# A change to a kernel

A Trainium2 kernel in Tile. Each change is traced through the code before it is run; then its result is given, and at the end why.

## The inputs

From the reference program:

~~~python
D_MODEL = 1024
BATCH = 1
SEQ = 512
DEPTH = 1
GLA_HEADS = 4
GLA_DK = 128
GLA_DV = 256
GLA_KEY = GLA_HEADS * GLA_DK
GLA_VAL = GLA_HEADS * GLA_DV
GLA_GATE_RANK = 16
GLA_GATE_NORM = 16.0
GLA_CHUNK = 64
SSM_INNER = 2 * D_MODEL
SSM_HEADDIM = 64
SSM_HEADS = SSM_INNER // SSM_HEADDIM
SSM_GROUPS = 4
SSM_HPG = SSM_HEADS // SSM_GROUPS
SSM_STATE = 128
SSM_CONV = 4
SSM_CHUNK = 128
SSM_BC = SSM_GROUPS * SSM_STATE
SSM_XBC = SSM_INNER + 2 * SSM_BC
FFN_HIDDEN = 2816
FFN_CONV = 3
PLE_DIM = 256
EPS = 1e-6
IN_SPLITS = (GLA_KEY, GLA_KEY, GLA_VAL, GLA_VAL, GLA_GATE_RANK,
             SSM_INNER, SSM_XBC, SSM_HEADS, D_MODEL, D_MODEL)
IN_WIDTH = sum(IN_SPLITS)
kernel_name = "hybrid_gla_ssd_gated_merge_block"
_first_inputs = setup_inputs
_narrow_inputs = setup_inputs
~~~

## The kernel

This version passes the check below. Parts that the changes do not touch are left out, as marked.

~~~python
from contextlib import ExitStack
import concourse.bass as bass
import concourse.tile as tile
from concourse import mybir
from concourse.masks import make_identity
from concourse._compat import with_exitstack
F32 = mybir.dt.float32
R = mybir.dt.float32r
AF = mybir.ActivationFunctionType
ALU = mybir.AluOpType
PSUM = bass.MemoryType.PSUM
P = 128
T = 512
NT = 4
D = 1024
KD = 8
EPS = 1e-6
GH = 4
GDV = 256
SG = 4
HPG = 8
FH = 2816
KF = FH // P
OFF_Q, OFF_K, OFF_V, OFF_G, OFF_ALR = 0, 512, 1024, 2048, 3072
OFF_Z = 3088
OFF_X = OFF_Z + 2048
OFF_DT = OFF_X + 3072
OFF_GA = OFF_DT + 32
OFF_GB = OFF_GA + 1024
def f32(ap):
    return ap.bitcast(F32)
@with_exitstack
def tile_hybrid_block(
    ctx: ExitStack,
    tc: tile.TileContext,
    x,
    p,
    mixer_norm,
    w_in,
    w_gla_gate,
    b_gla_gate,
    gla_norm,
    w_ssm_conv,
    b_ssm_conv,
    dt_bias,
    a_log,
    d_skip,
    ssm_norm,
    w_branch_a,
    w_branch_b,
    w_out,
    ffn_norm,
    w_ffn_up,
    w_ffn_conv,
    b_ffn_conv,
# ... lines 56 to 61 left out
):
    nc = tc.nc
    V, S, G, TE = nc.vector, nc.scalar, nc.gpsimd, nc.tensor
    cp = ctx.enter_context(tc.tile_pool(name="cp", bufs=1))
    wp = ctx.enter_context(tc.tile_pool(name="wp", bufs=1))
    hp = ctx.enter_context(tc.tile_pool(name="hp", bufs=1))
    pmm = ctx.enter_context(tc.tile_pool(name="pmm", bufs=1, space=PSUM))
    psm = ctx.enter_context(tc.tile_pool(name="psm", bufs=1, space=PSUM))
    def mm_ps(name):
        return pmm.tile([P, T], F32, tag="mm", name=name, bufs=4)
    def sm_ps(name):
        return psm.tile([P, T], F32, tag="sm", name=name, bufs=4)
    ident = cp.tile([P, P], F32, name="ident")
    make_identity(nc, ident)
    neghalf = cp.tile([P, 4], F32, name="neghalf")
    G.memset(neghalf, -0.5)
    cmask = cp.tile([P, P], F32, name="cmask")
    G.memset(cmask, 1.0)
    G.affine_select(
        out=cmask, in_=cmask, pattern=[[1, P]], compare_op=ALU.is_ge, fill=0.0,
        base=0, channel_multiplier=-1,
    )
    gmask = cp.tile([P, P], F32, name="gmask")
    G.memset(gmask, 1.0)
    G.affine_select(
        out=gmask, in_=gmask, pattern=[[1, P]], compare_op=ALU.is_ge, fill=0.0,
        base=0, channel_multiplier=-1,
    )
    G.memset(gmask[:64, 64:], 0.0)
    sel64 = cp.tile([64, 32], R, name="sel64")
    V.tensor_copy(sel64[0:32, :], ident[0:32, 0:32])
    V.tensor_copy(sel64[32:64, :], ident[32:64, 32:64])
    identr = cp.tile([P, P], R, name="identr")
    V.tensor_copy(identr, ident)
    far = cp.tile([P, P], F32, name="far")
    G.memset(far, 2.0**100)
    G.affine_select(
        out=far, in_=far, pattern=[[-1, P]], compare_op=ALU.is_ge, fill=0.0,
        base=-1, channel_multiplier=1,
    )
    farr = cp.tile([P, P], R, name="farr")
    V.tensor_copy(farr, far)
    def small(name, src, shape):
        t = cp.tile(shape, F32, name=name)
        G.dma_start(t, src)
        return t
    dtb = small("dtb", dt_bias, [32, 1])
    alog = small("alog", a_log, [32, 1])
    cw = small("cw", w_ssm_conv, [P, 24, 4])
    cb = small("cb", b_ssm_conv, [P, 24])
    ssn = small("ssn", ssm_norm, [P, 16])
    dsk = small("dsk", d_skip.to_broadcast([P, 32]), [P, 32])
    bga = small("bga", b_gla_gate, [P, GH])
    gln = small("gln", gla_norm, [P, 2])
    fw = small("fw", w_ffn_conv, [P, KF, 3])
    fb = small("fb", b_ffn_conv, [P, KF])
    wgt = cp.tile([48, 512], F32, name="wgt")
    G.dma_start(wgt[32:48, :], w_gla_gate)
    def gain_bc(name, src):
        t = cp.tile([P, D], F32, tag="gain", name=name, bufs=1)
        G.dma_start(t, src.to_broadcast([P, D]))
        return t
    nuid = [0]
    def uid():
        nuid[0] += 1
        return nuid[0]
    def wload(parts, kt, ncols):
        raw = wp.tile([P, kt, ncols], F32, tag="raw", name=f"raw{uid()}", bufs=2)
        c = 0
        for src in parts:
            n = src.shape[1]
            nc.sync.dma_start(
                raw[:, :, c : c + n], src.rearrange("(k p) n -> p k n", p=P)
            )
            c += n
        return raw
    def wsplit(raw, a, b, bufs=4):
        u = uid()
        hi = wp.tile([P, a, b], R, tag="whi", name=f"whi{u}", bufs=bufs)
        lo = wp.tile([P, a, b], R, tag="wlo", name=f"wlo{u}", bufs=bufs)
        S.copy(hi, raw)
        V.tensor_tensor(lo, raw, f32(hi), op=ALU.subtract)
        return hi, lo
    def mm3(ps, lh, ll, rh, rl, first, last):
        TE.matmul(ps, lhsT=lh, rhs=rh, start=first, stop=False)
        TE.matmul(ps, lhsT=lh, rhs=rl, start=False, stop=False)
        TE.matmul(ps, lhsT=ll, rhs=rh, start=False, stop=last)
    def proj_a(srcs, act, nk, emit, k0=0):
        ah, al = act
        i = 0
        while i < len(srcs):
            n = min(len(srcs) - i, 1024 // (nk * P) * 2)
            with tc.high_priority():
                raw = wload(srcs[i : i + n], nk, n * P)
            per = 1024 // (nk * P)
            for s in range(0, n, per):
                with tc.high_priority():
                    hi, lo = wsplit(raw[:, :, s * P : (s + per) * P], nk, per * P)
                for j in range(per):
                    ps = mm_ps(f"pa{uid()}")
                    for k in range(nk):
                        mm3(
                            ps,
                            hi[:, k, j * P : (j + 1) * P],
                            lo[:, k, j * P : (j + 1) * P],
                            ah[:, k0 + k, :],
                            al[:, k0 + k, :],
                            k == 0,
                            k == nk - 1,
                        )
                    emit(i + s + j, ps)
            i += n
    def proj_b(src, act, nk, emit):
        ah, al = act
        pss = [mm_ps(f"pb{uid()}") for _ in range(NT)]
        for k0 in range(0, nk, 4):
            n = min(4, nk - k0)
            with tc.high_priority():
                raw = wload([src[k0 * P : (k0 + n) * P, :]], n, 512)
            for k1 in range(0, n, 2):
                with tc.high_priority():
                    hi, lo = wsplit(raw[:, k1 : k1 + 2, :], 2, 512)
                for t in range(NT):
                    for kk in range(2):
                        k = k0 + k1 + kk
                        tok = slice(t * P, (t + 1) * P)
                        a, b = ah[:, k, tok], al[:, k, tok]
                        first, last = k == 0, k == nk - 1
                        TE.matmul(pss[t], lhsT=a, rhs=hi[:, kk, :], start=first, stop=False)
                        TE.matmul(pss[t], lhsT=a, rhs=lo[:, kk, :], start=False, stop=False)
                        TE.matmul(pss[t], lhsT=b, rhs=hi[:, kk, :], start=False, stop=last)
        for t in range(NT):
            emit(t, pss[t])
    def rsqrt_mean(dst, ssq, inv, n):
        G.tensor_scalar(out=dst, in0=ssq, scalar1=inv, scalar2=EPS, op0=ALU.mult, op1=ALU.add)
        G.tensor_tensor(dst, dst, neghalf[:, :n], op=ALU.pow)
    def norm_tile(pool, xt, gain, name):
        xn = pool.tile([P, D], F32, tag="xn", name=name, bufs=2)
        ss = cp.tile([P, 1], F32, tag="ss", name=name + "s", bufs=4)
        rs = cp.tile([P, 1], F32, tag="rs", name=name + "r", bufs=4)
        S.activation(xn, xt, AF.Square, accum_out=ss)
        rsqrt_mean(rs, ss, 1.0 / D, 1)
        V.scalar_tensor_tensor(out=xn, in0=xt, scalar=rs, in1=gain, op0=ALU.mult, op1=ALU.mult)
        return xn
    def transpose_split(xn, dst, t, name):
        dh, dl = dst
        tok = slice(t * P, (t + 1) * P)
        for h in range(2):
            ps = sm_ps(f"{name}{h}")
            for k in range(4):
                kk = 4 * h + k
                TE.transpose(ps[:, k * P : (k + 1) * P], xn[:, kk * P : (kk + 1) * P], ident)
            pv = ps.rearrange("p (k t) -> p k t", k=4)
            S.copy(dh[:, 4 * h : 4 * h + 4, tok], pv)
            V.tensor_tensor(
                dl[:, 4 * h : 4 * h + 4, tok], pv, f32(dh[:, 4 * h : 4 * h + 4, tok]), op=ALU.subtract
            )
    def new_hT(name):
        return (
            hp.tile([P, KD, T], R, tag="hTh", name=name + "h"),
            hp.tile([P, KD, T], R, tag="hTl", name=name + "l"),
        )
    hT = new_hT("h1")
    g1 = gain_bc("g1", mixer_norm)
    with tc.tile_pool(name="xin", bufs=1, reuse_waits="tile") as xin:
        for t in range(NT):
            xt = xin.tile([P, D], F32, tag="xt", name=f"xt{t}", bufs=4)
            nc.sync.dma_start(xt, x[t * P : (t + 1) * P, :])
            transpose_split(norm_tile(xin, xt, g1, f"xn{t}"), hT, t, f"xT{t}")
    mx = ctx.enter_context(ExitStack())
    ap_ = mx.enter_context(tc.tile_pool(name="accp", bufs=1, reuse_waits="tile"))
    accb = ap_.tile([P, KD, T], F32, name="accb")
    dx = ExitStack()
    dts = dx.enter_context(tc.tile_pool(name="dts", bufs=1, side="right"))
    alr = dts.tile([48, T], F32, name="alr")
    qt = dts.tile([P, NT, P], F32, name="qt")
    ncsT = dts.tile([64, T], R, name="ncsT")
    cdb = dts.tile([P, NT, 32], F32, name="cdb")
    with tc.tile_pool(name="dtp", bufs=1, reuse_waits="tile") as dtp:
        raw = wload([w_in[:, OFF_DT : OFF_DT + 32], w_in[:, OFF_ALR : OFF_ALR + 16]], KD, 48)
        dhi, dlo = wsplit(raw, KD, 48)
        ps = mm_ps("psdt")
        for k in range(KD):
            mm3(ps[:48, :], dhi[:, k, :], dlo[:, k, :], hT[0][:, k, :], hT[1][:, k, :], k == 0, k == KD - 1)
        S.copy(alr[32:48, :], ps[32:48, :])
        def tl(name):
            return dtp.tile([32, T], F32, name=name)
        xr, ab, s1, s2, qq = tl("dt_x"), tl("dt_ab"), tl("dt_s1"), tl("dt_s2"), tl("dt_q")
        Q = dtp.tile([P, T], F32, name="dt_Q")
        smask = dtp.tile([32, T], F32, name="smask")
        G.memset(smask, 1.0)
        G.memset(smask.rearrange("p (c l) -> p c l", c=NT)[:, :, 0:1], 0.0)
        ae = dtp.tile([32, 1], F32, name="ae")
        S.activation(ae, alog, AF.Exp)
        V.tensor_scalar(out=xr, in0=ps[:32, :], scalar1=dtb, scalar2=None, op0=ALU.add)
        V.scalar_tensor_tensor(out=ab, in0=xr, scalar=-1.0, in1=xr, op0=ALU.mult, op1=ALU.max)
        S.activation(ab, ab, AF.Exp, scale=-1.0)
        V.tensor_scalar(out=s1, in0=ab, scalar1=2.0, scalar2=None, op0=ALU.add)
        V.reciprocal(s1, s1)
        V.tensor_tensor(s1, ab, s1, op=ALU.mult)
        V.tensor_tensor(s2, s1, s1, op=ALU.mult)
        V.tensor_scalar(out=qq, in0=s2, scalar1=1.0 / 15.0, scalar2=None, op0=ALU.mult)
        for k in range(6, 0, -1):
            V.scalar_tensor_tensor(
                out=qq, in0=qq, scalar=1.0 / (2 * k + 1), in1=s2, op0=ALU.add, op1=ALU.mult
            )
        V.scalar_tensor_tensor(out=qq, in0=qq, scalar=1.0, in1=s1, op0=ALU.add, op1=ALU.mult)
        V.tensor_scalar(out=xr, in0=xr, scalar1=0.0, scalar2=None, op0=ALU.max)
        V.scalar_tensor_tensor(out=xr, in0=qq, scalar=2.0, in1=xr, op0=ALU.mult, op1=ALU.add)
        S.copy(Q[0:32, :], xr)
        V.tensor_scalar(out=s1, in0=xr, scalar1=ae, scalar2=None, op0=ALU.mult)
        V.tensor_tensor_scan(out=s2, data0=smask, data1=s1, initial=0.0, op0=ALU.mult, op1=ALU.add)
# ... lines 274 to 278 left out
        s2v = s2.rearrange("p (c l) -> p c l", c=NT)
        V.tensor_tensor(
            s1.rearrange("p (c l) -> p c l", c=NT), s2v, s2v[:, :, P - 1 : P].to_broadcast([32, NT, P]),
            op=ALU.subtract,
        )
        S.activation(s1, s1, AF.Exp)
        V.tensor_tensor(qq, s1, xr, op=ALU.mult)
        S.copy(Q[96:128, :], qq)
        ps = sm_ps("psq")
        for c in range(NT):
            TE.transpose(ps[:, c * P : (c + 1) * P], Q[:, c * P : (c + 1) * P], ident)
        V.tensor_copy(qt, ps.rearrange("p (c q) -> p c q", c=NT))
        ps = sm_ps("pscd")
        TE.matmul(
            ps[:, : NT * 32], lhsT=ident[:, P - 1 : P].to_broadcast([P, P]), rhs=qt[:, :, 64:96],
            start=True, stop=True,
        )
        V.tensor_copy(cdb, ps[:, : NT * 32].rearrange("p (c h) -> p c h", c=NT))
    sx = ExitStack()
    sp = sx.enter_context(tc.tile_pool(name="sp", bufs=1, reuse_waits="tile"))
    def heads(ap, c0, g):
        return qt[:, c0, ap + 8 * g : ap + 8 * g + 8].unsqueeze(2).to_broadcast([P, 8, 64])
    def h8(ap):
        return ap.rearrange("p (j d) -> p j d", j=8)
    st = {}
    def ssd_proj(g):
        Xg = sp.tile([P, NT, 512], F32, tag="Xg", name=f"Xg{g}", bufs=2)
        BT = sp.tile([P, T], F32, tag="BT", name=f"BT{g}", bufs=2)
        CT = sp.tile([P, T], F32, tag="CT", name=f"CT{g}", bufs=2)
        st[g] = dict(X=Xg, BT=BT, CT=CT)
        tiles = [16 + g, 20 + g] + [4 * g + i for i in range(4)]
        def emit(i, ps):
            ct = tiles[i]
            acc = sp.tile([P, T], F32, tag="acc", name=f"acc{ct}", bufs=2)
            S.activation(acc, ps, AF.Identity, scale=cw[:, ct, 3:4], bias=cb[:, ct : ct + 1])
            for s in (1, 2, 3):
                V.scalar_tensor_tensor(
                    out=acc[:, s:], in0=ps[:, : T - s], scalar=cw[:, ct, 3 - s : 4 - s], in1=acc[:, s:],
                    op0=ALU.mult, op1=ALU.add,
                )
            if i == 0:
                S.activation(BT, acc, AF.Silu)
            elif i == 1:
                S.activation(CT, acc, AF.Silu)
            else:
                S.activation(acc, acc, AF.Silu)
                pt = sm_ps(f"xt_{ct}")
                for c in range(NT):
                    TE.transpose(pt[:, c * P : (c + 1) * P], acc[:, c * P : (c + 1) * P], ident)
                S.copy(Xg[:, :, (i - 2) * P : (i - 1) * P], pt.rearrange("p (c d) -> p c d", c=NT))
        proj_a(
            [w_in[:, OFF_X + ct * P : OFF_X + (ct + 1) * P] for ct in tiles], hT, KD, emit
        )
    def ssd_z(g):
        sz = sp.tile([P, NT, 512], F32, tag="sz", name=f"sz{g}", bufs=1)
        st[g]["sz"] = sz
        proj_b(
            w_in[:, OFF_Z + 512 * g : OFF_Z + 512 * (g + 1)], hT, KD,
            lambda t, ps: S.activation(sz[:, t, :], ps, AF.Silu),
        )
    def ssd_core(g):
        Xg, BT, CT = st[g]["X"], st[g]["BT"], st[g]["CT"]
        ps = sm_ps(f"bt{g}")
        for c in range(NT):
            TE.transpose(ps[:, c * P : (c + 1) * P], BT[:, c * P : (c + 1) * P], ident)
        Bt = sp.tile([P, NT, P], F32, tag="Bt", name=f"Btok{g}", bufs=1)
        S.copy(Bt, ps.rearrange("p (c n) -> p c n", c=NT))
        ps = sm_ps(f"sc{g}")
        for c in range(NT):
            cc = slice(c * P, (c + 1) * P)
            TE.matmul(ps[:, cc], lhsT=BT[:, cc], rhs=CT[:, cc], start=True, stop=True)
        sc = sp.tile([P, NT, P], F32, tag="sc", name=f"scm{g}", bufs=1)
        V.tensor_tensor(
            sc, ps.rearrange("p (c l) -> p c l", c=NT), cmask.unsqueeze(1).to_broadcast([P, NT, P]), op=ALU.mult
        )
        state = None
        for c2 in range(2):
            L = sp.tile([P, 2, HPG, P], F32, tag="L", name=f"L{g}_{c2}", bufs=2)
            for j in range(HPG):
                h = 8 * g + j
                pb = sm_ps(f"bc{h}_{c2}")
                TE.matmul(
                    pb[:, :256], lhsT=sel64[:, h : h + 1].to_broadcast([64, P]),
                    rhs=ncsT[:, c2 * 256 : c2 * 256 + 256], start=True, stop=False,
                )
                TE.matmul(
                    pb[:, :256], lhsT=identr, rhs=farr.unsqueeze(1).to_broadcast([P, 2, P]), start=False, stop=True,
                )
                for ci in range(2):
                    S.activation(
                        L[:, ci, j, :], pb[:, ci * P : (ci + 1) * P], AF.Exp, scale=-1.0,
                        bias=qt[:, 2 * c2 + ci, 32 + h : 33 + h],
                    )
            for ci in range(2):
                c = 2 * c2 + ci
                cc = slice(c * P, (c + 1) * P)
                xdt = sp.tile([P, 512], F32, tag="xdt", name=f"xdt{g}_{c}", bufs=2)
                V.tensor_tensor(h8(xdt), h8(Xg[:, c, :]), heads(0, c, g), op=ALU.mult)
                V.tensor_tensor(
                    L[:, ci], L[:, ci], sc[:, c : c + 1, :].to_broadcast([P, HPG, P]), op=ALU.mult
                )
                po = None
                if c > 0:
                    po = sm_ps(f"yo{g}_{c}")
                    TE.matmul(po, lhsT=CT[:, cc], rhs=state, start=True, stop=True)
                py = sm_ps(f"yd{g}_{c}")
                for j in range(HPG):
                    TE.matmul(
                        py[:, j * 64 : (j + 1) * 64], lhsT=L[:, ci, j, :], rhs=xdt[:, j * 64 : (j + 1) * 64],
                        start=True, stop=True,
                    )
                if c < NT - 1:
                    xdc = sp.tile([P, 512], F32, tag="xdc", name=f"xdc{g}_{c}", bufs=2)
                    G.tensor_tensor(h8(xdc), h8(Xg[:, c, :]), heads(96, c, g), op=ALU.mult)
                    pst = sm_ps(f"st{g}_{c}")
                    TE.matmul(pst, lhsT=Bt[:, c, :], rhs=xdc, start=True, stop=True)
                    ns = sp.tile([P, 512], F32, tag="S", name=f"S{g}_{c}", bufs=2)
                    if c == 0:
                        S.copy(ns, pst)
                    else:
                        G.tensor_tensor(
                            h8(ns), h8(state),
                            cdb[:, c, 8 * g : 8 * g + 8].unsqueeze(2).to_broadcast([P, 8, 64]), op=ALU.mult,
                        )
                        V.tensor_tensor(ns, ns, pst, op=ALU.add)
                G.tensor_tensor(
                    h8(Xg[:, c, :]), h8(Xg[:, c, :]),
                    dsk[:, 8 * g : 8 * g + 8].unsqueeze(2).to_broadcast([P, 8, 64]), op=ALU.mult,
                )
                V.tensor_tensor(Xg[:, c, :], Xg[:, c, :], py, op=ALU.add)
                if c > 0:
                    yt = sp.tile([P, 512], F32, tag="yt", name=f"yt{g}_{c}", bufs=2)
                    V.tensor_tensor(h8(yt), h8(po), heads(64, c, g), op=ALU.mult)
                    V.tensor_tensor(Xg[:, c, :], Xg[:, c, :], yt, op=ALU.add)
                if c < NT - 1:
                    state = ns
    def ssd_gate(g):
        Xg, sz = st[g]["X"], st[g]["sz"]
        ss = cp.tile([P, 4], F32, tag="ss4", name=f"yss{g}", bufs=2)
        rs = cp.tile([P, 4], F32, tag="rs4", name=f"yrs{g}", bufs=2)
        for c in range(NT):
            V.tensor_tensor(Xg[:, c, :], Xg[:, c, :], sz[:, c, :], op=ALU.mult)
            S.activation(sz[:, c, :], Xg[:, c, :], AF.Square, accum_out=ss[:, c : c + 1])
        rsqrt_mean(rs, ss, 1.0 / 512, 4)
        for c in range(NT):
            V.tensor_scalar(out=Xg[:, c, :], in0=Xg[:, c, :], scalar1=rs[:, c : c + 1], scalar2=None, op0=ALU.mult)
        obh = sp.tile([P, 4, T], R, tag="obh", name=f"obh{g}", bufs=1)
        obl = sp.tile([P, 4, T], R, tag="obl", name=f"obl{g}", bufs=1)
        for k in range(4):
            ps = sm_ps(f"ot{g}_{k}")
            for c in range(NT):
                TE.transpose(ps[:, c * P : (c + 1) * P], Xg[:, c, k * P : (k + 1) * P], ident)
            gcol = ssn[:, 4 * g + k : 4 * g + k + 1]
            S.activation(obh[:, k, :], ps, AF.Copy, scale=gcol)
            V.scalar_tensor_tensor(
                out=obl[:, k, :], in0=ps, scalar=gcol, in1=f32(obh[:, k, :]), op0=ALU.mult, op1=ALU.subtract
            )
        def emit(n, ps):
            if g == 0:
                S.copy(accb[:, n, :], ps)
            else:
                V.tensor_tensor(accb[:, n, :], accb[:, n, :], ps, op=ALU.add)
        proj_a(
            [w_branch_b[512 * g : 512 * (g + 1), n * P : (n + 1) * P] for n in range(KD)],
            (obh, obl), 4, emit,
        )
    ssd_proj(0)
    for g in range(SG):
        ssd_core(g)
        if g + 1 < SG:
            ssd_proj(g + 1)
        ssd_z(g)
        ssd_gate(g)
    sx.close()
    gx = ExitStack()
    oap = gx.enter_context(tc.tile_pool(name="oap", bufs=1, reuse_waits="tile"))
    oah = oap.tile([P, KD, T], R, name="oah")
    oal = oap.tile([P, KD, T], R, name="oal")
    ggx = ExitStack()
    gp = ggx.enter_context(tc.tile_pool(name="gp", bufs=1, reuse_waits="tile"))
    gsm = gp.tile([P, T], F32, name="gsm")
# ... lines 460 to 463 left out
    for h in range(GH):
        ps = sm_ps(f"gg{h}")
        TE.matmul(ps, lhsT=wgt[32:48, h * P : (h + 1) * P], rhs=alr[32:48, :], start=True, stop=True)
        bc = gp.tile([P, T], F32, name=f"bcum{h}")
        e = gp.tile([P, T], F32, tag=f"E{1 + h // 2}", name=f"ge{h}", bufs=2)
        bcol = bga[:, h : h + 1]
        V.tensor_scalar(out=e, in0=ps, scalar1=bcol, scalar2=None, op0=ALU.add)
        V.tensor_scalar(out=bc, in0=e, scalar1=0.0, scalar2=None, op0=ALU.min)
        V.scalar_tensor_tensor(out=e, in0=e, scalar=-1.0, in1=e, op0=ALU.mult, op1=ALU.max)
        S.activation(e, e, AF.Exp, scale=-1.0)
        bcum.append(bc)
        gtmp.append(e)
    for h in range(GH):
        bc, e = bcum[h], gtmp[h]
        S.activation(e, e, AF.Ln, bias=1.0)
        V.tensor_tensor(e, bc, e, op=ALU.subtract)
        V.tensor_tensor_scan(out=bc, data0=gsm, data1=e, initial=0.0, op0=ALU.mult, op1=ALU.add)
    def c64(ap):
        return ap.rearrange("p (c l) -> p c l", c=8)
    def ev(ap, o):
        return ap.rearrange("p (c two l) -> p c two l", c=4, two=2)[:, :, o, :]
    def gla_pair_proj(hp2):
        qk = [None] * 4
        ex = []
        for hh in range(2):
            h = 2 * hp2 + hh
            bc = bcum[h]
            E1 = gp.tile([P, T], F32, tag="E1", name=f"E1_{h}", bufs=2)
            E2 = gp.tile([P, T], F32, tag="E2", name=f"E2_{h}", bufs=2)
            E3 = gp.tile([P, T], F32, tag="E3", name=f"E3_{h}", bufs=2)
# ... lines 494 to 497 left out
            ex.append((E1, E2, E3))
        def emit(i, ps):
            hh = i % 2
            h = 2 * hp2 + hh
            E1, E2, E3 = ex[hh]
            if i < 2:
                V.scalar_tensor_tensor(
                    out=E1, in0=ps, scalar=float(P) ** -0.5, in1=E1, op0=ALU.mult, op1=ALU.mult
                )
            else:
                V.tensor_tensor(E2, ps, E2, op=ALU.mult)
                V.tensor_tensor(E3, ps, E3, op=ALU.mult)
        dec = []
        for hh in range(2):
            h = 2 * hp2 + hh
            dc = gp.tile([P, 8], F32, tag="dc", name=f"dc{h}", bufs=2)
            V.tensor_copy(dc, c64(ex[hh][0])[:, :, 63])
            d2 = gp.tile([P, 4], F32, tag="d2", name=f"d2{h}", bufs=2)
# ... lines 516 to 523 left out
        v = gp.tile([P, NT, 512], F32, tag="v", name=f"v{hp2}", bufs=2)
        sg = gp.tile([P, NT, 512], F32, tag="sg", name=f"sg{hp2}", bufs=1)
# ... lines 526 to 534 left out
    def gla_core(h, ex, dec, v, sg):
# ... lines 536 to 539 left out
        ps = sm_ps(f"att{h}")
# ... lines 541 to 548 left out
        att = gp.tile([P, 4, P], F32, tag="att", name=f"attT{h}", bufs=1)
# ... lines 550 to 553 left out
        qi = gp.tile([P, T], F32, tag="qi", name=f"qi{h}", bufs=1)
        S.copy(ev(qi, 0), ev(qtl, 0))
        V.tensor_tensor(ev(qi, 1), ev(qtl, 1), dv[:, :, 0:1].to_broadcast([P, 4, 64]), op=ALU.mult)
        ks = gp.tile([P, T], F32, tag="ks", name=f"ks{h}", bufs=1)
        S.copy(ev(ks, 1), ev(kpr, 1))
        V.tensor_tensor(ev(ks, 0), ev(kpr, 0), dv[:, :, 1:2].to_broadcast([P, 4, 64]), op=ALU.mult)
        ps = sm_ps(f"kst{h}")
# ... lines 561 to 563 left out
        kt_ = gp.tile([P, 4, P], F32, tag="kst", name=f"kstok{h}", bufs=1)
        S.copy(kt_, ps.rearrange("p (c d) -> p c d", c=4))
        on = gp.tile([P, 4, 256], F32, tag="on", name=f"on{h}", bufs=1)
        state = None
        for p2 in range(2):
            po = sm_ps(f"o{h}_{p2}")
            ss = cp.tile([P, 2], F32, tag="ss2", name=f"oss{h}_{p2}", bufs=2)
            rs = cp.tile([P, 2], F32, tag="rs2", name=f"ors{h}_{p2}", bufs=2)
            for pi in range(2):
# ... lines 573 to 577 left out
                if pp < 3:
                    pu = sm_ps(f"u{h}_{pp}")
                    TE.matmul(pu[:, :256], lhsT=kt_[:, pp, :], rhs=v[:, pp, vc], start=True, stop=True)
                    ns = gp.tile([P, 256], F32, tag="gS", name=f"gS{h}_{pp}", bufs=2)
# ... lines 582 to 615 left out
    mtp = gx.enter_context(tc.tile_pool(name="mtp", bufs=1, reuse_waits="tile"))
    mth = mtp.tile([P, KD, T], R, name="mth")
    mtl = mtp.tile([P, KD, T], R, name="mtl")
    gates = {}
    def gate_pair(n0):
        def emit(i, ps):
            n, ab = n0 + i % 2, i // 2
            s = mtp.tile([P, T], F32, tag=f"sg{ab}", name=f"sgt{ab}_{n}", bufs=4)
            S.activation(s, ps, AF.Sigmoid)
            if ab == 1:
                G.tensor_tensor(s, s, accb[:, n, :], op=ALU.mult)
            gates[ab, n] = s
        proj_a(
            [w_in[:, o + (n0 + i) * P : o + (n0 + i + 1) * P] for o in (OFF_GA, OFF_GB) for i in range(2)],
            hT, KD, emit,
        )
    def branch_pair(n0):
        def emit(i, ps):
            n = n0 + i
            s = gates[0, n]
            V.tensor_tensor(s, s, ps, op=ALU.mult)
            V.tensor_tensor(s, s, gates[1, n], op=ALU.add)
            S.copy(mth[:, n, :], s)
            V.tensor_tensor(mtl[:, n, :], s, f32(mth[:, n, :]), op=ALU.subtract)
        proj_a([w_branch_a[:, (n0 + i) * P : (n0 + i + 1) * P] for i in range(2)], (oah, oal), KD, emit)
# ... lines 641 to 648 left out
    x2p = ctx.enter_context(tc.tile_pool(name="x2p", bufs=1, side="right", reuse_waits="tile"))
    x2 = [x2p.tile([P, D], F32, name=f"x2_{t}") for t in range(NT)]
# ... lines 651 to 653 left out
        cols = slice(h * 512, (h + 1) * 512)
# ... lines 655 to 662 left out
    with tc.tile_pool(name="fn", bufs=1, reuse_waits="tile") as fnp:
# ... lines 664 to 666 left out
    fp = fx.enter_context(tc.tile_pool(name="fp", bufs=1, reuse_waits="tile"))
    gTh = fp.tile([P, KF, T], R, name="gTh")
    gTl = fp.tile([P, KF, T], R, name="gTl")
    acts = {}
    def up_emit_for(n0):
        def emit(i, ps):
            n = n0 + i % 2
            if i < 2:
                acc = fp.tile([P, T], F32, tag="facc", name=f"facc{n}", bufs=3)
                S.activation(acc, ps, AF.Identity, scale=fw[:, n, 2:3], bias=fb[:, n : n + 1])
                for s in (1, 2):
                    V.scalar_tensor_tensor(
                        out=acc[:, s:], in0=ps[:, : T - s], scalar=fw[:, n, 2 - s : 3 - s], in1=acc[:, s:],
                        op0=ALU.mult, op1=ALU.add,
                    )
                S.activation(acc, acc, AF.Gelu_apprx_tanh)
                acts[n] = acc
            else:
                acc = acts[n]
                V.tensor_tensor(acc, acc, ps, op=ALU.mult)
                S.copy(gTh[:, n, :], acc)
                V.tensor_tensor(gTl[:, n, :], acc, f32(gTh[:, n, :]), op=ALU.subtract)
# ... lines 689 to 695 left out
        cols = slice(h * 512, (h + 1) * 512)
# ... lines 697 to 701 left out
    lp = ctx.enter_context(tc.tile_pool(name="lp", bufs=1, reuse_waits="tile"))
    pt = lp.tile([P, NT, 256], F32, name="pt")
    nc.scalar.dma_start(pt, p.rearrange("(t q) d -> q t d", q=P))
    pTh = lp.tile([P, 2, T], R, name="pTh")
    pTl = lp.tile([P, 2, T], R, name="pTl")
    for k in range(2):
        ps = sm_ps(f"pT{k}")
# ... lines 709 to 712 left out
    pj = [lp.tile([P, D], F32, name=f"pj{t}") for t in range(NT)]
# ... lines 714 to 717 left out
    for h in range(2):
        cols = slice(h * 512, (h + 1) * 512)
        proj_b(w_ple_proj[:, cols], (pTh, pTl), 2, lambda t, ps: S.copy(pj[t][:, cols], ps))
    g4 = gain_bc("g4", final_norm)
    for h in range(2):
        cols = slice(h * 512, (h + 1) * 512)
        def emit(t, ps):
            s = lp.tile([P, 512], F32, tag="psig", name=f"psig{h}_{t}", bufs=3)
            S.activation(s, ps, AF.Sigmoid)
            V.tensor_tensor(s, s, pj[t][:, cols], op=ALU.mult)
            V.tensor_tensor(x2[t][:, cols], x2[t][:, cols], s, op=ALU.add)
        proj_b(w_ple_gate[:, cols], h3, KD, emit)
    for t in range(NT):
        o = norm_tile(lp, x2[t], g4, f"on{t}")
        nc.sync.dma_start(out[t * P : (t + 1) * P, :], o)
def _layout(inputs):
    import numpy as np
    a = {k: np.asarray(v) for k, v in inputs.items()}
    cols = lambda v: v.reshape(-1, P).T
    lay = {
        "x": a["x"][0],
        "p": a["p"][0, 0],
        "mixer_norm": a["mixer_norm"],
        "w_in": a["w_in"][0],
        "w_gla_gate": a["w_gla_gate"][0],
        "b_gla_gate": cols(a["b_gla_gate"]),
        "gla_norm": cols(a["gla_norm"]),
        "w_ssm_conv": a["w_ssm_conv"][0].reshape(4, 24, P).transpose(2, 1, 0),
        "b_ssm_conv": cols(a["b_ssm_conv"]),
        "dt_bias": a["dt_bias"].reshape(32, 1),
        "a_log": a["a_log"].reshape(32, 1),
        "d_skip": a["d_skip"],
        "ssm_norm": cols(a["ssm_norm"]),
        "w_branch_a": a["w_branch_a"][0],
        "w_branch_b": a["w_branch_b"][0],
        "w_out": a["w_out"][0],
        "ffn_norm": a["ffn_norm"],
        "w_ffn_up": a["w_ffn_up"][0],
        "w_ffn_conv": a["w_ffn_conv"][0].reshape(3, KF, P).transpose(2, 1, 0),
        "b_ffn_conv": cols(a["b_ffn_conv"]),
# ... lines 758 to 760 left out
        "w_ple_proj": a["w_ple_proj"][0],
        "final_norm": a["final_norm"].reshape(1, -1),
    }
    return {k: np.ascontiguousarray(v) for k, v in lay.items()}
def kernel(**inputs):
    import numpy as _np
    import concourse.bacc as _bacc
    from concourse.bass_utils import run_bass_kernel_spmd as _run
    nc = _bacc.Bacc("TRN2", target_bir_lowering=False, num_devices=1)
    arrays, args = {}, []
    for name, a in _layout(inputs).items():
        arrays[f"in_{name}_dram"] = a
        args.append(
            nc.dram_tensor(f"in_{name}_dram", a.shape, mybir.dt.from_np(a.dtype), kind="ExternalInput").ap()
        )
    args.append(nc.dram_tensor("out_0_dram", (T, D), F32, kind="ExternalOutput").ap())
# ... lines 777 to 781 left out
~~~

## The check

Each version is built for the chip and then run in the instruction-level simulator with its race detector on. The run must end, and the outputs must be finite and agree with the reference within bounds. A version can fail by a data race, a semaphore race, a deadlock, NaN or inf, wrong values, a read of memory that it has not written, or a refusal by the build. The simulator fills memory that was never written with NaN and refuses most reads of bytes that still belong to an earlier tile. Tile gives a tile its slot at its first write; tiles of one tag take their slots in the order in which the code first writes them, while other ready work may be reordered; a deadlock over slots is found when the kernel is built. The race detector takes semaphore waits and drains, with what follows from them, as order. Queue order serves between TensorE's matmuls and transposes, except in the row-tile case below; on another engine it does not order a compute instruction's write after an earlier compute instruction's read, whatever the distance. It also counts as data races, when nothing orders them, two engines on one PSUM bank and 32-partition quadrant, reads included; two matmuls from different row tiles of one tiling mode into one bank and quadrant; and two Pool instructions in which different Q7 cores both read or both write the same 16 partitions, the cores being counted from each operand's start partition. A wait on an engine's compute instruction covers its earlier compute instructions. Most reads of SBUF or PSUM bytes last written under another tensor's name are refused, padding included.

## Change 1, to the kernel above

~~~diff
--- before.py
+++ after.py
@@ -38,21 +38,13 @@
     mixer_norm,
     w_in,
     w_gla_gate,
-    b_gla_gate,
-    gla_norm,
-    w_ssm_conv,
-    b_ssm_conv,
-    dt_bias,
-    a_log,
     d_skip,
-    ssm_norm,
+    params,
     w_branch_a,
     w_branch_b,
     w_out,
     ffn_norm,
     w_ffn_up,
-    w_ffn_conv,
-    b_ffn_conv,
     w_ffn_down,
     ple_norm,
     w_ple_gate,
@@ -91,35 +83,38 @@
     sel64 = cp.tile([64, 32], R, name="sel64")
     V.tensor_copy(sel64[0:32, :], ident[0:32, 0:32])
     V.tensor_copy(sel64[32:64, :], ident[32:64, 32:64])
-    identr = cp.tile([P, P], R, name="identr")
-    V.tensor_copy(identr, ident)
-    far = cp.tile([P, P], F32, name="far")
-    G.memset(far, 2.0**100)
-    G.affine_select(
-        out=far, in_=far, pattern=[[-1, P]], compare_op=ALU.is_ge, fill=0.0,
-        base=-1, channel_multiplier=1,
-    )
-    farr = cp.tile([P, P], R, name="farr")
-    V.tensor_copy(farr, far)
-    def small(name, src, shape):
-        t = cp.tile(shape, F32, name=name)
-        G.dma_start(t, src)
-        return t
-    dtb = small("dtb", dt_bias, [32, 1])
-    alog = small("alog", a_log, [32, 1])
-    cw = small("cw", w_ssm_conv, [P, 24, 4])
-    cb = small("cb", b_ssm_conv, [P, 24])
-    ssn = small("ssn", ssm_norm, [P, 16])
-    dsk = small("dsk", d_skip.to_broadcast([P, 32]), [P, 32])
-    bga = small("bga", b_gla_gate, [P, GH])
-    gln = small("gln", gla_norm, [P, 2])
-    fw = small("fw", w_ffn_conv, [P, KF, 3])
-    fb = small("fb", b_ffn_conv, [P, KF])
+    sel = cp.tile([P, 2, HPG, P], R, name="sel")
+    with tc.tile_pool(name="ktmp", bufs=1, reuse_waits="tile") as kt_p:
+        pick = kt_p.tile([P, 2, P], F32, name="pick")
+        G.memset(pick, 0.0)
+        for v in range(2):
+            G.affine_select(
+                out=pick[:, v, :], in_=pick[:, v, :], pattern=[[1, P]], compare_op=ALU.not_equal, fill=1.0,
+                base=64 - 64 * v, channel_multiplier=-1,
+            )
+        G.memset(pick[64:65, 0, :64], 0.0)
+        G.memset(pick[64:65, 0, 64:], 1.0)
+        G.memset(pick[64:65, 1, :], 0.0)
+        V.tensor_copy(sel[64:], pick[64:].unsqueeze(2).to_broadcast([64, 2, HPG, P]))
+    prm = cp.tile([P, 232], F32, name="prm")
+    dsk = cp.tile([P, 32], F32, name="dsk")
     wgt = cp.tile([48, 512], F32, name="wgt")
-    G.dma_start(wgt[32:48, :], w_gla_gate)
+    def load_params():
+        nc.sync.dma_start(prm, params)
+        nc.sync.dma_start(dsk, d_skip.to_broadcast([P, 32]))
+        nc.sync.dma_start(wgt[32:48, :], w_gla_gate)
+    cw = prm[:, 0:96].rearrange("p (n k) -> p n k", k=4)
+    cb = prm[:, 96:120]
+    ssn = prm[:, 120:136]
+    bga = prm[:, 136:140]
+    gln = prm[:, 140:142]
+    fw = prm[:, 142:208].rearrange("p (n k) -> p n k", k=3)
+    fb = prm[:, 208:230]
+    dtb = prm[:32, 230:231]
+    alog = prm[:32, 231:232]
     def gain_bc(name, src):
         t = cp.tile([P, D], F32, tag="gain", name=name, bufs=1)
-        G.dma_start(t, src.to_broadcast([P, D]))
+        nc.sync.dma_start(t, src.to_broadcast([P, D]))
         return t
     nuid = [0]
     def uid():
@@ -222,12 +217,17 @@
             hp.tile([P, KD, T], R, tag="hTl", name=name + "l"),
         )
     hT = new_hT("h1")
-    g1 = gain_bc("g1", mixer_norm)
     with tc.tile_pool(name="xin", bufs=1, reuse_waits="tile") as xin:
+        xts = []
         for t in range(NT):
             xt = xin.tile([P, D], F32, tag="xt", name=f"xt{t}", bufs=4)
             nc.sync.dma_start(xt, x[t * P : (t + 1) * P, :])
-            transpose_split(norm_tile(xin, xt, g1, f"xn{t}"), hT, t, f"xT{t}")
+            if t == 0:
+                g1 = gain_bc("g1", mixer_norm)
+            xts.append(xt)
+        for t in range(NT):
+            transpose_split(norm_tile(xin, xts[t], g1, f"xn{t}"), hT, t, f"xT{t}")
+    load_params()
     mx = ctx.enter_context(ExitStack())
     ap_ = mx.enter_context(tc.tile_pool(name="accp", bufs=1, reuse_waits="tile"))
     accb = ap_.tile([P, KD, T], F32, name="accb")
@@ -235,65 +235,8 @@
     dts = dx.enter_context(tc.tile_pool(name="dts", bufs=1, side="right"))
     alr = dts.tile([48, T], F32, name="alr")
     qt = dts.tile([P, NT, P], F32, name="qt")
-    ncsT = dts.tile([64, T], R, name="ncsT")
+    ncsT = dts.tile([P, T], R, name="ncsT")
     cdb = dts.tile([P, NT, 32], F32, name="cdb")
-    with tc.tile_pool(name="dtp", bufs=1, reuse_waits="tile") as dtp:
-        raw = wload([w_in[:, OFF_DT : OFF_DT + 32], w_in[:, OFF_ALR : OFF_ALR + 16]], KD, 48)
-        dhi, dlo = wsplit(raw, KD, 48)
-        ps = mm_ps("psdt")
-        for k in range(KD):
-            mm3(ps[:48, :], dhi[:, k, :], dlo[:, k, :], hT[0][:, k, :], hT[1][:, k, :], k == 0, k == KD - 1)
-        S.copy(alr[32:48, :], ps[32:48, :])
-        def tl(name):
-            return dtp.tile([32, T], F32, name=name)
-        xr, ab, s1, s2, qq = tl("dt_x"), tl("dt_ab"), tl("dt_s1"), tl("dt_s2"), tl("dt_q")
-        Q = dtp.tile([P, T], F32, name="dt_Q")
-        smask = dtp.tile([32, T], F32, name="smask")
-        G.memset(smask, 1.0)
-        G.memset(smask.rearrange("p (c l) -> p c l", c=NT)[:, :, 0:1], 0.0)
-        ae = dtp.tile([32, 1], F32, name="ae")
-        S.activation(ae, alog, AF.Exp)
-        V.tensor_scalar(out=xr, in0=ps[:32, :], scalar1=dtb, scalar2=None, op0=ALU.add)
-        V.scalar_tensor_tensor(out=ab, in0=xr, scalar=-1.0, in1=xr, op0=ALU.mult, op1=ALU.max)
-        S.activation(ab, ab, AF.Exp, scale=-1.0)
-        V.tensor_scalar(out=s1, in0=ab, scalar1=2.0, scalar2=None, op0=ALU.add)
-        V.reciprocal(s1, s1)
-        V.tensor_tensor(s1, ab, s1, op=ALU.mult)
-        V.tensor_tensor(s2, s1, s1, op=ALU.mult)
-        V.tensor_scalar(out=qq, in0=s2, scalar1=1.0 / 15.0, scalar2=None, op0=ALU.mult)
-        for k in range(6, 0, -1):
-            V.scalar_tensor_tensor(
-                out=qq, in0=qq, scalar=1.0 / (2 * k + 1), in1=s2, op0=ALU.add, op1=ALU.mult
-            )
-        V.scalar_tensor_tensor(out=qq, in0=qq, scalar=1.0, in1=s1, op0=ALU.add, op1=ALU.mult)
-        V.tensor_scalar(out=xr, in0=xr, scalar1=0.0, scalar2=None, op0=ALU.max)
-        V.scalar_tensor_tensor(out=xr, in0=qq, scalar=2.0, in1=xr, op0=ALU.mult, op1=ALU.add)
-        S.copy(Q[0:32, :], xr)
-        V.tensor_scalar(out=s1, in0=xr, scalar1=ae, scalar2=None, op0=ALU.mult)
-        V.tensor_tensor_scan(out=s2, data0=smask, data1=s1, initial=0.0, op0=ALU.mult, op1=ALU.add)
-        S.copy(Q[32:64, :], s2)
-        S.copy(ncsT[0:32, :], s2)
-        V.tensor_tensor(ab, s2, f32(ncsT[0:32, :]), op=ALU.subtract)
-        S.copy(ncsT[32:64, :], ab)
-        S.activation(Q[64:96, :], s2, AF.Exp, scale=-1.0)
-        s2v = s2.rearrange("p (c l) -> p c l", c=NT)
-        V.tensor_tensor(
-            s1.rearrange("p (c l) -> p c l", c=NT), s2v, s2v[:, :, P - 1 : P].to_broadcast([32, NT, P]),
-            op=ALU.subtract,
-        )
-        S.activation(s1, s1, AF.Exp)
-        V.tensor_tensor(qq, s1, xr, op=ALU.mult)
-        S.copy(Q[96:128, :], qq)
-        ps = sm_ps("psq")
-        for c in range(NT):
-            TE.transpose(ps[:, c * P : (c + 1) * P], Q[:, c * P : (c + 1) * P], ident)
-        V.tensor_copy(qt, ps.rearrange("p (c q) -> p c q", c=NT))
-        ps = sm_ps("pscd")
-        TE.matmul(
-            ps[:, : NT * 32], lhsT=ident[:, P - 1 : P].to_broadcast([P, P]), rhs=qt[:, :, 64:96],
-            start=True, stop=True,
-        )
-        V.tensor_copy(cdb, ps[:, : NT * 32].rearrange("p (c h) -> p c h", c=NT))
     sx = ExitStack()
     sp = sx.enter_context(tc.tile_pool(name="sp", bufs=1, reuse_waits="tile"))
     def heads(ap, c0, g):
@@ -305,7 +248,7 @@
         Xg = sp.tile([P, NT, 512], F32, tag="Xg", name=f"Xg{g}", bufs=2)
         BT = sp.tile([P, T], F32, tag="BT", name=f"BT{g}", bufs=2)
         CT = sp.tile([P, T], F32, tag="CT", name=f"CT{g}", bufs=2)
-        st[g] = dict(X=Xg, BT=BT, CT=CT)
+        st.setdefault(g, {}).update(X=Xg, BT=BT, CT=CT)
         tiles = [16 + g, 20 + g] + [4 * g + i for i in range(4)]
         def emit(i, ps):
             ct = tiles[i]
@@ -330,11 +273,11 @@
             [w_in[:, OFF_X + ct * P : OFF_X + (ct + 1) * P] for ct in tiles], hT, KD, emit
         )
     def ssd_z(g):
-        sz = sp.tile([P, NT, 512], F32, tag="sz", name=f"sz{g}", bufs=1)
-        st[g]["sz"] = sz
+        sz = [sp.tile([P, 512], F32, tag="sz", name=f"sz{g}_{t}", bufs=4) for t in range(NT)]
+        st.setdefault(g, {})["sz"] = sz
         proj_b(
             w_in[:, OFF_Z + 512 * g : OFF_Z + 512 * (g + 1)], hT, KD,
-            lambda t, ps: S.activation(sz[:, t, :], ps, AF.Silu),
+            lambda t, ps: S.activation(sz[t], ps, AF.Silu),
         )
     def ssd_core(g):
         Xg, BT, CT = st[g]["X"], st[g]["BT"], st[g]["CT"]
@@ -351,31 +294,30 @@
         V.tensor_tensor(
             sc, ps.rearrange("p (c l) -> p c l", c=NT), cmask.unsqueeze(1).to_broadcast([P, NT, P]), op=ALU.mult
         )
+        V.tensor_copy(
+            sel[:64], sel64[:, 8 * g : 8 * g + 8].unsqueeze(1).unsqueeze(3).to_broadcast([64, 2, HPG, P])
+        )
+        Ls = [sp.tile([P, HPG, P], F32, tag="L", name=f"L{g}_{c}", bufs=4) for c in range(NT)]
+        for j in range(HPG):
+            h = 8 * g + j
+            pb = sm_ps(f"bc{h}").rearrange("p (c v l) -> p c v l", c=NT, v=2)
+            nv = ncsT.rearrange("p (c v l) -> p c v l", c=NT, v=2)
+            for v in range(2):
+                TE.matmul(pb[:, :, v, :], lhsT=sel[:, v, j, :], rhs=nv[:, :, v, :], start=True, stop=True)
+            for c in range(NT):
+                S.activation(
+                    Ls[c][:, j, :].rearrange("p (v l) -> p v l", v=2), pb[:, c], AF.Exp, scale=-1.0,
+                    bias=qt[:, c, 32 + h : 33 + h],
+                )
         state = None
-        for c2 in range(2):
-            L = sp.tile([P, 2, HPG, P], F32, tag="L", name=f"L{g}_{c2}", bufs=2)
-            for j in range(HPG):
-                h = 8 * g + j
-                pb = sm_ps(f"bc{h}_{c2}")
-                TE.matmul(
-                    pb[:, :256], lhsT=sel64[:, h : h + 1].to_broadcast([64, P]),
-                    rhs=ncsT[:, c2 * 256 : c2 * 256 + 256], start=True, stop=False,
-                )
-                TE.matmul(
-                    pb[:, :256], lhsT=identr, rhs=farr.unsqueeze(1).to_broadcast([P, 2, P]), start=False, stop=True,
-                )
-                for ci in range(2):
-                    S.activation(
-                        L[:, ci, j, :], pb[:, ci * P : (ci + 1) * P], AF.Exp, scale=-1.0,
-                        bias=qt[:, 2 * c2 + ci, 32 + h : 33 + h],
-                    )
-            for ci in range(2):
-                c = 2 * c2 + ci
+        if True:
+            for c in range(NT):
+                L = Ls[c]
                 cc = slice(c * P, (c + 1) * P)
                 xdt = sp.tile([P, 512], F32, tag="xdt", name=f"xdt{g}_{c}", bufs=2)
                 V.tensor_tensor(h8(xdt), h8(Xg[:, c, :]), heads(0, c, g), op=ALU.mult)
                 V.tensor_tensor(
-                    L[:, ci], L[:, ci], sc[:, c : c + 1, :].to_broadcast([P, HPG, P]), op=ALU.mult
+                    L, L, sc[:, c : c + 1, :].to_broadcast([P, HPG, P]), op=ALU.mult
                 )
                 po = None
                 if c > 0:
@@ -384,7 +326,7 @@
                 py = sm_ps(f"yd{g}_{c}")
                 for j in range(HPG):
                     TE.matmul(
-                        py[:, j * 64 : (j + 1) * 64], lhsT=L[:, ci, j, :], rhs=xdt[:, j * 64 : (j + 1) * 64],
+                        py[:, j * 64 : (j + 1) * 64], lhsT=L[:, j, :], rhs=xdt[:, j * 64 : (j + 1) * 64],
                         start=True, stop=True,
                     )
                 if c < NT - 1:
@@ -417,8 +359,8 @@
         ss = cp.tile([P, 4], F32, tag="ss4", name=f"yss{g}", bufs=2)
         rs = cp.tile([P, 4], F32, tag="rs4", name=f"yrs{g}", bufs=2)
         for c in range(NT):
-            V.tensor_tensor(Xg[:, c, :], Xg[:, c, :], sz[:, c, :], op=ALU.mult)
-            S.activation(sz[:, c, :], Xg[:, c, :], AF.Square, accum_out=ss[:, c : c + 1])
+            V.tensor_tensor(Xg[:, c, :], Xg[:, c, :], sz[c], op=ALU.mult)
+            S.activation(sz[c], Xg[:, c, :], AF.Square, accum_out=ss[:, c : c + 1])
         rsqrt_mean(rs, ss, 1.0 / 512, 4)
         for c in range(NT):
             V.tensor_scalar(out=Xg[:, c, :], in0=Xg[:, c, :], scalar1=rs[:, c : c + 1], scalar2=None, op0=ALU.mult)
@@ -433,6 +375,8 @@
             V.scalar_tensor_tensor(
                 out=obl[:, k, :], in0=ps, scalar=gcol, in1=f32(obh[:, k, :]), op0=ALU.mult, op1=ALU.subtract
             )
+        st[g]["ob"] = (obh, obl)
+    def ssd_branch(g):
         def emit(n, ps):
             if g == 0:
                 S.copy(accb[:, n, :], ps)
@@ -440,15 +384,87 @@
                 V.tensor_tensor(accb[:, n, :], accb[:, n, :], ps, op=ALU.add)
         proj_a(
             [w_branch_b[512 * g : 512 * (g + 1), n * P : (n + 1) * P] for n in range(KD)],
-            (obh, obl), 4, emit,
-        )
+            st[g]["ob"], 4, emit,
+        )
+    ssd_z(0)
+    if True:
+        raw = wload([w_in[:, OFF_DT : OFF_DT + 32], w_in[:, OFF_ALR : OFF_ALR + 16]], KD, 48)
+        dhi, dlo = wsplit(raw, KD, 48)
+        ps = mm_ps("psdt")
+        for k in range(KD):
+            mm3(ps[:48, :], dhi[:, k, :], dlo[:, k, :], hT[0][:, k, :], hT[1][:, k, :], k == 0, k == KD - 1)
+        S.copy(alr[32:48, :], ps[32:48, :])
+        def tl(tag, name, rows=32):
+            return sp.tile([rows, T], F32, tag=tag, name=name, bufs=2)
+        xr, ab = tl("xdt", "dt_x"), tl("xdt", "dt_ab")
+        s1, s2 = tl("xdc", "dt_s1"), tl("xdc", "dt_s2")
+        qq, Q = tl("yt", "dt_q"), tl("yt", "dt_Q", P)
+        smask = tl("S", "smask")
+        G.memset(smask, 1.0)
+        G.memset(smask.rearrange("p (c l) -> p c l", c=NT)[:, :, 0:1], 0.0)
+        far = sp.tile([P, 64], F32, tag="S", name="far", bufs=2)
+        G.memset(far, 2.0**100)
+        G.affine_select(
+            out=far, in_=far, pattern=[[-1, 64]], compare_op=ALU.is_ge, fill=0.0, base=-65, channel_multiplier=1,
+        )
+        G.memset(far[64:65, :], 2.0**100)
+        V.tensor_copy(
+            ncsT[64:, :].rearrange("p (c l) -> p c l", l=64), far[64:, :].unsqueeze(1).to_broadcast([64, 8, 64])
+        )
+        ae = cp.tile([32, 1], F32, name="ae")
+        S.activation(ae, alog, AF.Exp)
+        V.tensor_scalar(out=xr, in0=ps[:32, :], scalar1=dtb, scalar2=None, op0=ALU.add)
+        V.scalar_tensor_tensor(out=ab, in0=xr, scalar=-1.0, in1=xr, op0=ALU.mult, op1=ALU.max)
+        S.activation(ab, ab, AF.Exp, scale=-1.0)
+        V.tensor_scalar(out=s1, in0=ab, scalar1=2.0, scalar2=None, op0=ALU.add)
+        V.reciprocal(s1, s1)
+        V.tensor_tensor(s1, ab, s1, op=ALU.mult)
+        V.tensor_tensor(s2, s1, s1, op=ALU.mult)
+        V.tensor_scalar(out=qq, in0=s2, scalar1=1.0 / 15.0, scalar2=None, op0=ALU.mult)
+        for k in range(6, 0, -1):
+            V.scalar_tensor_tensor(
+                out=qq, in0=qq, scalar=1.0 / (2 * k + 1), in1=s2, op0=ALU.add, op1=ALU.mult
+            )
+        V.scalar_tensor_tensor(out=qq, in0=qq, scalar=1.0, in1=s1, op0=ALU.add, op1=ALU.mult)
+        V.tensor_scalar(out=xr, in0=xr, scalar1=0.0, scalar2=None, op0=ALU.max)
+        V.scalar_tensor_tensor(out=xr, in0=qq, scalar=2.0, in1=xr, op0=ALU.mult, op1=ALU.add)
+        S.copy(Q[0:32, :], xr)
+        V.tensor_scalar(out=s1, in0=xr, scalar1=ae, scalar2=None, op0=ALU.mult)
+        V.tensor_tensor_scan(out=s2, data0=smask, data1=s1, initial=0.0, op0=ALU.mult, op1=ALU.add)
+        S.copy(Q[32:64, :], s2)
+        S.copy(ncsT[0:32, :], s2)
+        V.tensor_tensor(ab, s2, f32(ncsT[0:32, :]), op=ALU.subtract)
+        S.copy(ncsT[32:64, :], ab)
+        S.activation(Q[64:96, :], s2, AF.Exp, scale=-1.0)
+        s2v = s2.rearrange("p (c l) -> p c l", c=NT)
+        V.tensor_tensor(
+            s1.rearrange("p (c l) -> p c l", c=NT), s2v, s2v[:, :, P - 1 : P].to_broadcast([32, NT, P]),
+            op=ALU.subtract,
+        )
+        S.activation(s1, s1, AF.Exp)
+        V.tensor_tensor(qq, s1, xr, op=ALU.mult)
+        S.copy(Q[96:128, :], qq)
+        ps = sm_ps("psq")
+        for c in range(NT):
+            TE.transpose(ps[:, c * P : (c + 1) * P], Q[:, c * P : (c + 1) * P], ident)
+        V.tensor_copy(qt, ps.rearrange("p (c q) -> p c q", c=NT))
+        ps = sm_ps("pscd")
+        TE.matmul(
+            ps[:, : NT * 32], lhsT=ident[:, P - 1 : P].to_broadcast([P, P]), rhs=qt[:, :, 64:96],
+            start=True, stop=True,
+        )
+        V.tensor_copy(cdb, ps[:, : NT * 32].rearrange("p (c h) -> p c h", c=NT))
     ssd_proj(0)
     for g in range(SG):
         ssd_core(g)
+        if g > 0:
+            ssd_branch(g - 1)
+        if g > 0:
+            ssd_z(g)
         if g + 1 < SG:
             ssd_proj(g + 1)
-        ssd_z(g)
         ssd_gate(g)
+    ssd_branch(SG - 1)
     sx.close()
     gx = ExitStack()
     oap = gx.enter_context(tc.tile_pool(name="oap", bufs=1, reuse_waits="tile"))
@@ -734,27 +750,29 @@
     import numpy as np
     a = {k: np.asarray(v) for k, v in inputs.items()}
     cols = lambda v: v.reshape(-1, P).T
+    params = np.zeros((P, 232), np.float32)
+    params[:, 0:96] = a["w_ssm_conv"][0].reshape(4, 24, P).transpose(2, 1, 0).reshape(P, 96)
+    params[:, 96:120] = cols(a["b_ssm_conv"])
+    params[:, 120:136] = cols(a["ssm_norm"])
+    params[:, 136:140] = cols(a["b_gla_gate"])
+    params[:, 140:142] = cols(a["gla_norm"])
+    params[:, 142:208] = a["w_ffn_conv"][0].reshape(3, KF, P).transpose(2, 1, 0).reshape(P, 66)
+    params[:, 208:230] = cols(a["b_ffn_conv"])
+    params[:32, 230] = a["dt_bias"][0]
+    params[:32, 231] = a["a_log"][0]
     lay = {
         "x": a["x"][0],
         "p": a["p"][0, 0],
         "mixer_norm": a["mixer_norm"],
         "w_in": a["w_in"][0],
         "w_gla_gate": a["w_gla_gate"][0],
-        "b_gla_gate": cols(a["b_gla_gate"]),
-        "gla_norm": cols(a["gla_norm"]),
-        "w_ssm_conv": a["w_ssm_conv"][0].reshape(4, 24, P).transpose(2, 1, 0),
-        "b_ssm_conv": cols(a["b_ssm_conv"]),
-        "dt_bias": a["dt_bias"].reshape(32, 1),
-        "a_log": a["a_log"].reshape(32, 1),
         "d_skip": a["d_skip"],
-        "ssm_norm": cols(a["ssm_norm"]),
+        "params": params,
         "w_branch_a": a["w_branch_a"][0],
         "w_branch_b": a["w_branch_b"][0],
         "w_out": a["w_out"][0],
         "ffn_norm": a["ffn_norm"],
         "w_ffn_up": a["w_ffn_up"][0],
-        "w_ffn_conv": a["w_ffn_conv"][0].reshape(3, KF, P).transpose(2, 1, 0),
-        "b_ffn_conv": cols(a["b_ffn_conv"]),
         "w_ffn_down": a["w_ffn_down"][0],
         "ple_norm": a["ple_norm"],
         "w_ple_gate": a["w_ple_gate"][0],
~~~

### Trace

1. Hunks, in order.
 - Signature: nine small parameter tensors become one `params`.
 - Constants: `identr`, `far` and `farr` go. `sel` [128,2,8,128] arrives in `cp`, and `pick` in a short pool `ktmp`. `prm` [128,232] is read through slices. The small DMAs and `gain_bc` move to SP.
 - Front: all four `xt` loads come first, with `g1` after the first. `load_params()` follows the norm.
 - `ncsT` grows to 128 partitions, and the dt block moves below into tags `xdt`, `xdc`, `yt` and `S` of `sp`.
 - `sz` becomes four tiles with bufs=4. `L` becomes four tiles of [128,8,128].
 - Mask and decay: two matmuls of K=128 per head, each over 256 columns of one `sm` bank.
 - Order: `ssd_z(0)` goes first, and `ssd_branch(g-1)` runs after `ssd_core(g)`.
 - `_layout` packs `params`.

2. Arguments. The `lay` order is x, p, mixer_norm, w_in, w_gla_gate, d_skip, params, w_branch_a, and so on, which matches the signature. The columns 0:96, 96:120, 120:136, 136:140, 140:142, 142:208, 208:230, 230 and 231 match the slices. Is `a["dt_bias"][0]` a row of 32? `d_skip` is passed unreshaped and broadcast to [P,32], so it has a leading 1. The shape of `dt_bias` is not printed, but the other per-layer tensors carry DEPTH=1.

3. Selector. `affine_select` with `not_equal` keeps the input where base-p+l is not 0.
 - v=0 has base 64, so the one sits at l=p-64 (p=64 gives l=0, p=127 gives l=63).
 - v=1 has base 0, so the one sits at l=p. Rows 64..127 are the ones used.
 - Then row 64 is patched: v=0 gets 0 for l<64 and 1 for l>=64, and v=1 gets all 0.

4. `far`: kept where -65+p-l>=0, that is l<=p-65. Row 64 is then filled with 2^100, row 65 has l=0 and row 127 has l=0..62. Products by source position m:
 - v=0, m=0: row 64 is zero, so nothing is masked.
 - v=0, m=5: row 69 masks l=0..4.
 - v=0, m=100: row 64 masks every l in 0..63.
 - v=1, m=64: row 64 is zero, so nothing is masked. m=100: row 100 masks l=0..35, tokens 64..99.
 - v=1, m<64: nothing.
 This is exactly token < m. exp(-(2^100)+bias) is 0, and 0 times 2^100 is 0, so no NaN arises.

5. Lower half. `sel[:64]` copies `sel64[:, 8g:8g+8]`, so rows 8g+j and 32+8g+j pick the high and low parts of head 8g+j. For g=0, j=0 these are rows 0 and 32; for g=3, j=7 they are 31 and 63. All 128 rows of `sel` and `ncsT` are written (0:32, 32:64, 64:) before the first `bc` matmul. The rewrite of `sel[:64]` for g+1 is a write after reads that Tile tracks.

6. PSUM. Do two `start=True` matmuls in one bank lose data? Per the Trainium skill's PSUM page, `first_mm` clears bits and not data. Neither group accumulates afterwards, and the columns are disjoint. `pb[:, c]` is [128,2,64], matching the rearranged `Ls[c][:, j, :]`.

7. Slots of the dt block. `xdt` holds xr and ab, `xdc` s1 and s2, `yt` qq and Q, `S` smask and far: two each, all bufs=2. In `ssd_core(0)`, xdt0 needs the slot of xr or of ab; xr's last reader is the `qq` product. S0_0 needs the slot of smask or of far; smask is last read by the scan. None of these waits on something later. `dt_Q` is written in rows 0:32, 32:64, 64:96 and 96:128 before its transposes.

8. Loop slots. g=0: core(0), proj(1), gate(0). g=1: core(1), branch(0), z(1), proj(2), gate(1). g=3: core(3), branch(2), z(3), gate(3), then branch(3). z(1) needs the four sz0 tiles, freed by gate(0). proj(2) needs Xg0, freed by gate(0). gate(1) rewrites `obh` after branch(0) has read it. L1_0..3 wait for core(0) only. `proj_b` takes four `mm` banks, and psdt takes one after an emit. No cycle is seen.

9. Space during SSD, in bytes.
 - `cp`: 512+32+512+512+128+8192+928+128+2048+4096, plus small statistics 512 and `ae` 32, is 17632.
 - `wp` 49152, `hp` 32768, `accb` 16384, `dts` 6656.
 - `sp`: Xg 16384, BT, CT and acc 12288, sz 8192, Bt and sc 4096, L 16384, xdt, xdc, S and yt 16384, obh and obl 16384, together 90112.
 Total 212704 against 208 KiB = 212992. It fits with 288 to spare.

10. Other phases, since `cp` grew by about 6.5 KB.
 - FFN: 17632+49152+32768, x2 16384, gTh and gTl 90112, facc 6144 is 212192, which fits.
 - GLA: oap 32768 and the printed `gp` tiles 61568, with accb, give 210272 without `dts` and 216928 with it. Does `dts` overlap the full `gp`? It is a right-side pool with its own stack `dx`, whose last printed reader is the gate loop over `alr`. Its closing is in left-out lines. The separate stack suits a close before `v` and `sg` are written, but this stays unproved.

11. Pool neighbours. `G.memset(pick[64:65, ...])` starts at partition 64, so its core is counted as 0. The full-height `affine_select` reaches partition 64 with core 4. Is this ordered? The patch to v=0 overlaps bytes of the v=0 select, and the v=1 patch those of the v=1 select, so Tile records write-after-write edges. The Trainium skill's GPSIMD page says program order is no barrier between cores, so a semaphore wait is needed; Tile owns those. The first patch touches no byte of the v=1 select just before it, though it shares its partitions. If edges go by exact bytes alone, that pair is open under the 16-partition rule. A coarser edge closes it.

12. Later Pool work after the last patch is `rsqrt_mean`. `xin` may reuse `pick`'s bytes, in which case `xt0` waits for the copy into `sel`, which waits for the patch; the addresses are not printed. `far[64:65]` overlaps its own select, and the Vector copy into `ncsT` follows it before `qt`, which `xdc` reads.

13. DMA. `prm`, `dsk` and `wgt` are written on SP before the first traced reader (`alog`, `cw`). Only `wgt[32:48]` is read. `gain_bc` on SP waits for earlier norm readers, which need nothing behind it.

14. Weighing. The arithmetic of the new mask, the slots and the printed sums hold. The riskiest new accesses are the one-partition Pool patches at partition 64, closed by the overlap edges except perhaps for the v=0 patch beside the v=1 select. Next comes GLA space, closed only if `dx` closes early. Neither is a certain fault, so a pass is forecast, with a data race as the first alternative and a space refusal second.

Verdict before the run: it passes the check (chance of passing: 66 in 100).

### Result

The version was refused by the build.

~~~text
ValueError: Not enough space for pool "gp" with 60.125 kb per partition, max_allocated=0 in MemoryType.SB. There was 56.125 kb per partition left
  Pool allocated at kernel.py:474
  line 796, in kernel: tile_hybrid_block(tc, *args)
~~~

## Trying a fix

Step 10 found it: pool "gp" needs 60.125 kb, its 61568 bytes, and the 56.125 kb left matches its case with `dts` still open. The shortfall is 4 kb; `sel`, 8 kb in `cp` but used only by SSD, must end with `sp`.

~~~diff
--- before.py
+++ after.py
@@ -84,17 +84,4 @@
     V.tensor_copy(sel64[0:32, :], ident[0:32, 0:32])
     V.tensor_copy(sel64[32:64, :], ident[32:64, 32:64])
-    sel = cp.tile([P, 2, HPG, P], R, name="sel")
-    with tc.tile_pool(name="ktmp", bufs=1, reuse_waits="tile") as kt_p:
-        pick = kt_p.tile([P, 2, P], F32, name="pick")
-        G.memset(pick, 0.0)
-        for v in range(2):
-            G.affine_select(
-                out=pick[:, v, :], in_=pick[:, v, :], pattern=[[1, P]], compare_op=ALU.not_equal, fill=1.0,
-                base=64 - 64 * v, channel_multiplier=-1,
-            )
-        G.memset(pick[64:65, 0, :64], 0.0)
-        G.memset(pick[64:65, 0, 64:], 1.0)
-        G.memset(pick[64:65, 1, :], 0.0)
-        V.tensor_copy(sel[64:], pick[64:].unsqueeze(2).to_broadcast([64, 2, HPG, P]))
     prm = cp.tile([P, 232], F32, name="prm")
     dsk = cp.tile([P, 32], F32, name="dsk")
@@ -240,4 +227,16 @@
     sx = ExitStack()
     sp = sx.enter_context(tc.tile_pool(name="sp", bufs=1, reuse_waits="tile"))
+    sel = sp.tile([P, 2, HPG, P], R, tag="sel", name="sel", bufs=1)
+    pick = sp.tile([P, 2, P], F32, tag="acc", name="pick", bufs=2)
+    G.memset(pick, 0.0)
+    for v in range(2):
+        G.affine_select(
+            out=pick[:, v, :], in_=pick[:, v, :], pattern=[[1, P]], compare_op=ALU.not_equal, fill=1.0,
+            base=64 - 64 * v, channel_multiplier=-1,
+        )
+    V.memset(pick[64:65, 0, :64], 0.0)
+    V.memset(pick[64:65, 0, 64:], 1.0)
+    V.memset(pick[64:65, 1, :], 0.0)
+    V.tensor_copy(sel[64:], pick[64:].unsqueeze(2).to_broadcast([64, 2, HPG, P]))
     def heads(ap, c0, g):
         return qt[:, c0, ap + 8 * g : ap + 8 * g + 8].unsqueeze(2).to_broadcast([P, 8, 64])
~~~

With `sel` in `sp`, 64.125 kb remain for the 60.125 kb of `gp`, and the SSD total is unchanged. `pick` borrows an `acc` slot, free after one copy. Its one-partition patches move to Vector, so no Pool core at partition 64 meets the full-height Pool writes of `far`. Remaining risks are the Pool patch of `far[64:65]` and later faults that the refusal hid; neither looks likely. Chance of passing: 80 in 100.

The patched version passed the check.

The run confirms that moving `sel` cures the refusal; it was not run on a chip. "must end with `sp`" is too strong: freeing any 4 kb open at that point would let `gp` fit. "no Pool core at partition 64" is false, since `G.memset(far[64:65, :], 2.0**100)` stays on Pool. Moving `pick`'s patches to Vector was not tested alone. Given up is building the selector before the norm; `pick` now shares `acc` slots.

## Why change 1 failed

By the message, `gp` is charged its full size per partition at the line that opens it. The space left agrees with the printed sums, to within 160 bytes, only if `dts` is counted among the open pools. `dts` counts because it is still open when `gp` opens. Before the change `cp` summed to 11072 bytes, which left 64032 for `gp`, enough even with `dts` open. The change put `sel` in a pool that stays open to the end, though its printed reader is `ssd_core`.

On a chip. The build refuses this version, so no program exists and nothing reaches a chip.

The trace in hindsight. Step 10 had both totals, then took it that closing `dts` "before `v` and `sg` are written" would be early enough, called this unproved and left the matter to unprinted lines. That charges a pool tile by tile at first write, mixing slot assignment with the reservation of the pool's space.

The printed order suggests it, and the space left in the message settles it: `gp` is entered, `gsm` is allocated from it, and only then does the gate loop read `alr`. By the space left, `dx` closes later, and both pools are open together.

Step 14 then ranked a possible race above this refusal. The runs do not decide the suspicion of step 11: the first was refused before any simulation, and the patched version has `pick`'s one-partition patches on Vector. Step 9's spare of 288 bytes is about 128 by the message's figures, with the result unchanged.

To carry over. When a pool grows, add up the open pools, at full size, at its own opening and at each later opening while it stays open. A pool opened earlier whose tile is read after that opening is likely still open, and should be counted when its closing line is not visible.
